# A change to a kernel

A Trainium2 kernel in Tile. Each change is traced through the code before it is run; then its result is given, and at the end why.

## The reference

~~~python
import jax, jax.numpy as jnp
from jax import lax
import numpy as np
D_MODEL = 1024
BATCH = 1
SEQ = 2048
DEPTH = 2
HEAD_DIM = 64
N_HEADS_A = D_MODEL // HEAD_DIM
WIDTH_A = N_HEADS_A * HEAD_DIM
N_Q_HEADS_B = D_MODEL // HEAD_DIM
N_KV_HEADS_B = 4
GROUP_B = N_Q_HEADS_B // N_KV_HEADS_B
WIDTH_B = N_Q_HEADS_B * HEAD_DIM
KV_WIDTH_B = N_KV_HEADS_B * HEAD_DIM
WINDOW = 128
Q_BLOCK = 128
ROT_DIM = HEAD_DIM // 4
ROPE_THETA = 500000.0
EPS = 1e-6
N_A_LAYERS = DEPTH // 2
N_B_LAYERS = DEPTH - N_A_LAYERS
kernel_name = "yoco_fox_swa_sink_hybrid"
def rmsnorm(x, g):
    xf = x.astype(jnp.float32)
    y = xf * lax.rsqrt(jnp.mean(xf * xf, axis=-1, keepdims=True) + EPS)
    return (y * g.astype(jnp.float32)).astype(x.dtype)
def partial_rope(x, positions):
    x_rot, x_pass = x[..., :ROT_DIM], x[..., ROT_DIM:]
    half = ROT_DIM // 2
    inv_freq = jnp.power(jnp.float32(ROPE_THETA), -jnp.arange(0, ROT_DIM, 2, dtype=jnp.float32) / ROT_DIM)
    ang = positions.astype(jnp.float32)[:, None] * inv_freq[None, :]
    cos = jnp.cos(ang)[None, :, None, :]
    sin = jnp.sin(ang)[None, :, None, :]
    xr = x_rot.astype(jnp.float32)
    x1, x2 = xr[..., :half], xr[..., half:]
    rot = jnp.concatenate([x1 * cos - x2 * sin, x1 * sin + x2 * cos], axis=-1)
    return jnp.concatenate([rot.astype(x.dtype), x_pass], axis=-1)
def fox_attention(q, k, v, log_f):
    b, s, h, d = q.shape
    nb = s // Q_BLOCK
    scale = HEAD_DIM ** -0.5
    c = jnp.cumsum(log_f, axis=1)
    c_k = jnp.transpose(c, (0, 2, 1))
    q_blocks = jnp.moveaxis(q.reshape(b, nb, Q_BLOCK, h, d), 1, 0)
    c_blocks = jnp.moveaxis(c_k.reshape(b, h, nb, Q_BLOCK), 2, 0)
    k_pos = jnp.arange(s)
    def block(args):
        idx, qi, ci = args
        logits = jnp.einsum('bqhd,bkhd->bhqk', qi, k, preferred_element_type=jnp.float32) * scale
        logits = logits + ci[..., :, None] - c_k[..., None, :]
        q_pos = idx * Q_BLOCK + jnp.arange(Q_BLOCK)
        causal = k_pos[None, :] <= q_pos[:, None]
        logits = jnp.where(causal, logits, -jnp.inf)
        p = jax.nn.softmax(logits, axis=-1)
        return jnp.einsum('bhqk,bkhd->bqhd', p.astype(v.dtype), v)
    out = lax.map(block, (jnp.arange(nb), q_blocks, c_blocks))
    return jnp.moveaxis(out, 0, 1).reshape(b, s, h, d)
def swa_sink_attention(q, k, v, sinks):
    b, s, hq, d = q.shape
    hkv = k.shape[2]
    g = hq // hkv
    nb = s // WINDOW
    scale = HEAD_DIM ** -0.5
    qb = q.reshape(b, nb, WINDOW, hkv, g, d)
    pad = ((0, 0), (WINDOW, 0), (0, 0), (0, 0))
    kb = jnp.pad(k, pad).reshape(b, nb + 1, WINDOW, hkv, d)
    vb = jnp.pad(v, pad).reshape(b, nb + 1, WINDOW, hkv, d)
    k_band = jnp.concatenate([kb[:, :-1], kb[:, 1:]], axis=2)
    v_band = jnp.concatenate([vb[:, :-1], vb[:, 1:]], axis=2)
    logits = jnp.einsum('bnqhgd,bnkhd->bnhgqk', qb, k_band, preferred_element_type=jnp.float32) * scale
    diff = (jnp.arange(WINDOW)[:, None] + WINDOW) - jnp.arange(2 * WINDOW)[None, :]
    in_window = (diff >= 0) & (diff < WINDOW)
    k_abs = jnp.arange(nb)[:, None] * WINDOW + jnp.arange(2 * WINDOW)[None, :] - WINDOW
    valid = in_window[None] & (k_abs >= 0)[:, None, :]
    logits = jnp.where(valid[None, :, None, None], logits, -jnp.inf)
    sink = jnp.broadcast_to(sinks.astype(jnp.float32).reshape(1, 1, hkv, g, 1, 1), logits.shape[:-1] + (1,))
    probs = jax.nn.softmax(jnp.concatenate([logits, sink], axis=-1), axis=-1)[..., :-1]
    out = jnp.einsum('bnhgqk,bnkhd->bnqhgd', probs.astype(v.dtype), v_band)
    return out.reshape(b, s, hq, d)
def setup_inputs(seed: int = 0) -> dict:
    key = jax.random.key(seed)
    ks = jax.random.split(key, 20)
    f32 = jnp.float32
    in_a = 3 * WIDTH_A + N_HEADS_A + WIDTH_A
    in_b = WIDTH_B + WIDTH_B
    return {
        "x": jax.random.normal(ks[0], (BATCH, SEQ, D_MODEL), f32),
        "positions": jnp.arange(SEQ, dtype=jnp.int32),
        "norm_a_g": 1.0 + 0.02 * jax.random.normal(ks[1], (N_A_LAYERS, D_MODEL), f32),
        "w_in_a": jax.random.normal(ks[2], (N_A_LAYERS, D_MODEL, in_a), f32) * D_MODEL ** -0.5,
        "b_forget": 3.0 + 0.1 * jax.random.normal(ks[3], (N_A_LAYERS, N_HEADS_A), f32),
        "qnorm_a_g": 1.0 + 0.02 * jax.random.normal(ks[4], (N_A_LAYERS, HEAD_DIM), f32),
        "knorm_a_g": 1.0 + 0.02 * jax.random.normal(ks[5], (N_A_LAYERS, HEAD_DIM), f32),
        "w_out_a": jax.random.normal(ks[6], (N_A_LAYERS, WIDTH_A, D_MODEL), f32) * WIDTH_A ** -0.5,
        "kv_norm_g": 1.0 + 0.02 * jax.random.normal(ks[7], (D_MODEL,), f32),
        "w_kv": jax.random.normal(ks[8], (D_MODEL, 2 * KV_WIDTH_B), f32) * D_MODEL ** -0.5,
        "knorm_b_g": 1.0 + 0.02 * jax.random.normal(ks[9], (HEAD_DIM,), f32),
        "norm_b_g": 1.0 + 0.02 * jax.random.normal(ks[10], (N_B_LAYERS, D_MODEL), f32),
        "w_in_b": jax.random.normal(ks[11], (N_B_LAYERS, D_MODEL, in_b), f32) * D_MODEL ** -0.5,
        "qnorm_b_g": 1.0 + 0.02 * jax.random.normal(ks[12], (N_B_LAYERS, HEAD_DIM), f32),
        "sinks": 0.5 * jax.random.normal(ks[13], (N_B_LAYERS, N_Q_HEADS_B), f32),
        "w_out_b": jax.random.normal(ks[14], (N_B_LAYERS, WIDTH_B, D_MODEL), f32) * WIDTH_B ** -0.5,
    }
def reference(x, positions, norm_a_g, w_in_a, b_forget, qnorm_a_g, knorm_a_g, w_out_a,
              kv_norm_g, w_kv, knorm_b_g, norm_b_g, w_in_b, qnorm_b_g, sinks, w_out_b):
    b, s, _ = x.shape
    h = x
    k_shared = None
    v_shared = None
    for layer in range(DEPTH):
        if layer < N_A_LAYERS:
            i = layer
            u = rmsnorm(h, norm_a_g[i])
            proj = u @ w_in_a[i]
            q, k, v, f_logit, gate = jnp.split(
                proj, [WIDTH_A, 2 * WIDTH_A, 3 * WIDTH_A, 3 * WIDTH_A + N_HEADS_A], axis=-1)
            q = rmsnorm(q.reshape(b, s, N_HEADS_A, HEAD_DIM), qnorm_a_g[i])
            k = rmsnorm(k.reshape(b, s, N_HEADS_A, HEAD_DIM), knorm_a_g[i])
            v = v.reshape(b, s, N_HEADS_A, HEAD_DIM)
            log_f = jax.nn.log_sigmoid((f_logit + b_forget[i]).astype(jnp.float32))
            o = fox_attention(q, k, v, log_f).reshape(b, s, WIDTH_A)
            h = h + (o * jax.nn.silu(gate)) @ w_out_a[i]
        else:
            if layer == N_A_LAYERS:
                u_kv = rmsnorm(h, kv_norm_g)
                k_s, v_s = jnp.split(u_kv @ w_kv, [KV_WIDTH_B], axis=-1)
                k_shared = partial_rope(rmsnorm(k_s.reshape(b, s, N_KV_HEADS_B, HEAD_DIM), knorm_b_g), positions)
                v_shared = v_s.reshape(b, s, N_KV_HEADS_B, HEAD_DIM)
            j = layer - N_A_LAYERS
            u = rmsnorm(h, norm_b_g[j])
            q, gate = jnp.split(u @ w_in_b[j], [WIDTH_B], axis=-1)
            q = partial_rope(rmsnorm(q.reshape(b, s, N_Q_HEADS_B, HEAD_DIM), qnorm_b_g[j]), positions)
            o = swa_sink_attention(q, k_shared, v_shared, sinks[j]).reshape(b, s, WIDTH_B)
            h = h + (o * jax.nn.silu(gate)) @ w_out_b[j]
    return h
_drawn_inputs = setup_inputs
def setup_inputs(seed=0):
    import zlib
    import numpy as np
    out = dict(_drawn_inputs(seed))
    spreads = {}
    factors = {'norm_a_g': 8.0,
     'b_forget': 4.541,
     'qnorm_a_g': 8.0,
     'knorm_a_g': 8.0,
     'kv_norm_g': 8.0,
     'knorm_b_g': 8.0,
     'norm_b_g': 8.0,
     'qnorm_b_g': 8.0,
     'sinks': 200.0}
    for name, (base, spread) in spreads.items():
        noise = np.random.default_rng([zlib.crc32(name.encode()), seed]).standard_normal(out[name].shape)
        drawn = base * np.exp(spread * noise) if base else spread * noise
        out[name] = __import__('jax').numpy.asarray(drawn.astype(out[name].dtype))
    for name, factor in factors.items():
        out[name] = (out[name] * factor).astype(out[name].dtype)
    return out
~~~

## The kernel

This version passes the check below. Parts that the changes do not touch are left out, as marked.

~~~python
import math
from contextlib import ExitStack
from functools import partial
import numpy as np
import concourse.bass as bass
import concourse.tile as tile
from concourse import mybir
from concourse._compat import with_exitstack
F32 = mybir.dt.float32
F32R = mybir.dt.float32r
BF16 = mybir.dt.bfloat16
I32 = mybir.dt.int32
AF = mybir.ActivationFunctionType
ALU = mybir.AluOpType
AX = mybir.AxisListType
PSUM = bass.MemoryType.PSUM
DRAM = bass.MemoryType.DRAM
P = 128
S = 2048
D = 1024
NTB = S // P
NDT = D // P
H = 16
HD = 64
NKV = 4
G = H // NKV
CH = 512
NCH = S // CH
EPS = 1e-6
NEG = -1e30
ROT = 16
THETA = 500000.0
V_LAG = 3
AHEAD = 13
SUM_LAG = 5
LOAD_AT = 5
PREP_AT = 6
FILL = 0.94
NORM_AHEAD = 2
QK_LAG = 1
JOBS_AT = (1, 4, 7, 10)
T_LAG_B = 3
V_LAG_B = 4
O_LAG_B = 8
B_AHEAD = 4
FEED_1 = 0
FEED_2 = 6
SLOTS = dict(big=8, st=4, wr=2, wh=9, wl=9, sq=2, qn=3, rot=1, ro1=1, ro2=2)
BANKS = dict(b2=3, pa=1, pb=1)
def r_(ap):
    return ap.bitcast(F32R)
def f_(ap):
    return ap.bitcast(F32)
class Trunk:
    def __init__(self, ctx, tc, a, out):
        self.ctx, self.tc, self.nc, self.a, self.out = ctx, tc, tc.nc, a, out
        dr = ctx.enter_context(tc.tile_pool(name="dram", bufs=1, space=DRAM))
        self.d = {
            name: dr.tile(shape, F32, name=name, tag=name)
            for name, shape in (
                ("qa", [H, P, S]),
                ("ka", [H, P, S]),
                ("va", [H, S, P]),
                ("ca", [2, H, S]),
                ("ma", [H * NCH, CH]),
                ("ut", [NCH, 2, NDT, P, CH]),
                ("wg", [NDT, P, 4, 2, 2, P]),
                ("gt", [D, S]),
                ("om", [D, S]),
                ("oc", [D, S]),
                ("rd", [H, S]),
                ("h1", [S, D]),
                ("qb", [H, P, S]),
                ("kb", [NKV, P, S]),
                ("vb", [NKV, S, P]),
                ("gtb", [D, S]),
            )
        }
        self.const = ctx.enter_context(tc.tile_pool(name="const", bufs=1))
        self.mem = ctx.enter_context(tc.tile_pool(name="mem", bufs=1))
        self.acc = ctx.enter_context(tc.tile_pool(name="acc", bufs=1, space=PSUM))
    def sb(self, tag, shape, dt=F32, bufs=None):
        return self.mem.tile(shape, dt, name=tag, tag=tag, bufs=bufs or SLOTS[tag])
    def ps(self, tag, shape):
        return self.acc.tile(shape, F32, name=tag, tag=tag, bufs=BANKS[tag])
    def constants(self):
        nc, cp, a = self.nc, self.const, self.a
        def select(view, src, pattern, base, cm, fill):
            nc.gpsimd.affine_select(
                out=view, in_=src, pattern=pattern, compare_op=ALU.is_ge,
                fill=fill, base=base, channel_multiplier=cm,
            )
        def tile_(name, shape, dt=F32):
            return cp.tile(shape, dt, name=name, tag=name)
        self.ones = tile_("ones", [P, P])
        nc.gpsimd.memset(self.ones, 1.0)
        self.tri = tile_("tri", [P, P])
        select(self.tri, self.ones, [[1, P]], 0, -1, 0.0)
        self.ident = tile_("ident", [P, P])
        select(self.ident, self.tri, [[-1, P]], 0, 1, 0.0)
        self.identb = tile_("identb", [P, P], BF16)
        nc.vector.tensor_copy(self.identb, self.ident)
        self.mask_s = tile_("mask_s", [P, 2 * P], BF16)
        nc.gpsimd.memset(self.mask_s[:, :P], NEG)
        nc.gpsimd.memset(self.mask_s[:, P:], 0.0)
        select(self.mask_s[:, P:], self.mask_s[:, P:], [[1, P]], 0, -1, NEG)
        self.band = tile_("band", [P, 2, P], BF16)
        nc.gpsimd.memset(self.band, 0.0)
        select(self.band[:, 0, :], self.band[:, 0, :], [[1, P]], -1, -1, NEG)
        select(self.band[:, 1, :], self.band[:, 1, :], [[-1, P]], 0, 1, NEG)
        self.loads = []
        warm = tile_("warm", [P, 1])
        nc.scalar.activation(warm, self.ones[:, :1], AF.Sqrt)
        def vector(name, n, views):
            t = tile_(name, [P, n])
            for rows, src in views:
                self.loads.append((t[rows], src))
            return t
        def column(name, src, n):
            return vector(name, n, [(slice(0, P), src.rearrange("(t p) -> p t", p=P))])
        def pair_column(name, src):
            col = src.rearrange("(p o) -> p o", o=1)
            return vector(name, 1, [(slice(0, HD), col), (slice(HD, P), col)])
        def row(name, src, n):
            return vector(name, n, [(slice(0, P), src.to_broadcast([P, n]))])
# ... lines 126 to 137 left out
    def load_vectors(self, loads):
        for t, src in loads:
            self.nc.sync.dma_start(out=t, in_=src, allow_slow_non_contiguous=True)
    def vectors(self):
        nc = self.nc
        self.load_vectors(self.loads[1:])
        for t in (self.g_qb, self.g_kb):
            for s in range(2):
                nc.vector.memset(t[s * HD : s * HD + ROT, :], 1.0)
        nc.vector.tensor_single_scalar(self.nsink, self.sink, -1.0, ALU.mult)
    def angles(self):
        nc, a = self.nc, self.a
        sh = [P, NTB, 8]
        pi = self.sb("sq", [P, NTB], I32)
        nc.sync.dma_start(
            out=pi, in_=a["positions"].rearrange("(t p) -> p t", p=P),
            allow_slow_non_contiguous=True,
        )
        pf = self.sb("qn", [P, NTB])
        nc.vector.tensor_copy(pf, pi)
        inv = np.power(
            np.float32(THETA), -np.arange(0, ROT, 2, dtype=np.float32) / np.float32(ROT)
        ).astype(np.float32)
        ang, k = self.sb("qn", sh), self.sb("sq", sh)
        for i in range(8):
            nc.vector.tensor_single_scalar(ang[:, :, i], pf, float(inv[i]), ALU.mult)
        magic = 12582912.0
        nc.vector.tensor_scalar(
            k, ang, float(np.float32(1.0 / (2.0 * math.pi))), magic, ALU.mult, ALU.add
        )
        nc.vector.tensor_single_scalar(k, k, magic, ALU.subtract)
# ... lines 169 to 171 left out
        for c in (c1, c2, c3):
            nc.vector.scalar_tensor_tensor(ang, k, -c, ang, ALU.mult, ALU.add)
        cst = self.const.tile([P, 2, NTB, 8], F32, name="cossin", tag="cossin")
        cs, sn = cst[:, 0], cst[:, 1]
# ... lines 176 to 178 left out
        nc.vector.tensor_tensor(cs, cs, sn, ALU.max)
        nc.vector.tensor_scalar(cs, cs, -1.0, float(np.float32(math.pi / 2)), ALU.mult, ALU.add)
        nc.scalar.activation(cst, cst, AF.Sin)
        self.cs, self.sn = cs, sn
    def rotary(self, g):
        nc = self.nc
        t = self.sb("rot", [P, 2, NTB, ROT])
        C, T = t[:, 0], t[:, 1]
        def gb(lo):
            return g[:, lo : lo + 8].unsqueeze(1).to_broadcast([P, NTB, 8])
        nc.vector.tensor_tensor(C[:, :, :8], self.cs, gb(0), ALU.mult)
        nc.vector.tensor_tensor(C[:, :, 8:], self.cs, gb(8), ALU.mult)
        nc.vector.scalar_tensor_tensor(T[:, :, :8], self.sn, -1.0, gb(8), ALU.mult, ALU.mult)
        nc.vector.tensor_tensor(T[:, :, 8:], self.sn, gb(0), ALU.mult)
        return C, T
    def flip(self, out, in_):
        self.nc.tensor.transpose(out, in_, self.ident)
    def rstd(self, sm, n, count):
        nc = self.nc
        ss, v, r, t = (sm[:, i, :n] for i in range(4))
        nc.vector.tensor_scalar(v, ss, 1.0 / count, EPS, ALU.mult, ALU.add)
        nc.scalar.activation(t, v, AF.Sqrt)
        nc.vector.reciprocal(r, t)
        nc.vector.tensor_tensor(t, r, r, ALU.mult)
        nc.vector.scalar_tensor_tensor(t, t, -0.5, v, ALU.mult, ALU.mult)
        nc.vector.scalar_tensor_tensor(r, t, 1.5, r, ALU.add, ALU.mult)
        return r
    def norm(self, src, tb, junk):
        nc = self.nc
        xt = self.sb(("st", "wr")[tb % 2], [P, D])
        nc.sync.dma_start(out=xt, in_=src[tb * P : (tb + 1) * P, :])
        sm = self.sb("sm", [P, 4, 8], bufs=4)
        nc.scalar.activation(
            junk, xt.rearrange("p (c t) -> p c t", t=P), AF.Square, accum_out=sm[:, 0, :1]
        )
        r = self.rstd(sm, 1, D)
        nc.vector.tensor_scalar(xt, xt, r, None, ALU.mult)
        return xt
    def norm_transpose(self, xt, uh, ul):
        nc = self.nc
        ps = self.ps("b2", [P, NDT, P])
        for dt in range(NDT):
            self.flip(ps[:, dt, :], xt[:, dt * P : (dt + 1) * P])
        nc.scalar.copy(uh, ps)
        nc.vector.tensor_tensor(ul, ps, f_(uh), ALU.subtract)
    def weights(self, src, c0, w, gain=None, extra=None, into=None):
        nc = self.nc
        hs, ls = [], []
        parts = [(c0, w, 0)] + ([(extra[0], extra[1], w)] if extra else [])
        tw = w + (extra[1] if extra else 0)
        for dt in range(NDT):
            if dt % 2 == 0:
# ... lines 231 to 239 left out
            if into is None:
                h = self.sb("wh", [P, CH], F32R)[:, :tw]
                lo = self.sb("wl", [P, CH], F32R)[:, :tw]
            else:
                h, lo = into(dt)
            if gain is None:
                nc.scalar.copy(h, raw)
                nc.vector.tensor_tensor(lo, raw, f_(h), ALU.subtract)
            else:
                g = gain[:, dt : dt + 1]
                nc.scalar.activation(h, raw, AF.Copy, scale=g)
# ... lines 251 to 254 left out
    def qk_norm(self, ps, nh, tb, rope):
        nc = self.nc
        pv = ps.rearrange("p (h d) -> p h d", d=HD)
        sq = self.sb("sq", [P, nh, HD])
# ... lines 259 to 264 left out
        if rope is not None:
            C, T = rope
            t1, t2 = self.sb("ro1", [P, nh, ROT]), self.sb("ro2", [P, nh, ROT])
            def bc(tab, lo, n):
                return tab[:, tb, lo : lo + n].unsqueeze(1).to_broadcast([P, nh, n])
# ... lines 270 to 274 left out
    def qk_transpose(self, qn, nh, gain, stage, t0, tag):
        nc = self.nc
        np_ = nh // 2
        tps = self.ps(tag, [P, np_, P])
        qf = qn.rearrange("p h d -> p (h d)")
        for j in range(np_):
            self.flip(tps[:, j, :], qf[:, j * P : (j + 1) * P])
        hv, lv = (s[:, :, t0 : t0 + P] for s in stage)
        nc.scalar.activation(r_(hv), tps, AF.Copy, scale=gain)
        nc.vector.scalar_tensor_tensor(r_(lv), tps, gain, hv, ALU.mult, ALU.subtract)
    def qk_store(self, stage, dst, p0, np_, t0, w, hi_first):
        view = dst.rearrange("(p s) r t -> s r p t", s=2)
        for which, t in enumerate(stage):
            r0 = 0 if hi_first == (which == 0) else HD
            for s in range(2):
                self.nc.sync.dma_start(
                    out=view[s, r0 : r0 + HD, p0 : p0 + np_, t0 : t0 + w],
                    in_=t[s * HD : (s + 1) * HD],
                )
    def v_tile(self, ps, nh, dst):
        nc = self.nc
        st = self.sb("sq" if nh <= 4 else "st", [P, nh, P])
        pv = ps.rearrange("p (h d) -> p h d", d=HD)
        nc.scalar.copy(r_(st[:, :, :HD]), pv)
        nc.vector.tensor_tensor(r_(st[:, :, HD:]), pv, st[:, :, :HD], ALU.subtract)
        nc.sync.dma_start(out=dst, in_=st)
    def to_row(self, m, dram, row):
        nc = self.nc
        nc.sync.dma_start(
            out=dram.rearrange("(j q) -> q j", q=P), in_=f_(m), allow_slow_non_contiguous=True
        )
        nc.sync.dma_start(out=f_(row), in_=dram.rearrange("(o n) -> o n", o=1))
# ... lines 307 to 309 left out
        def parts(tb):
            ch, t0 = divmod(tb * P, CH)
            if ch not in uh:
                uh[ch] = self.sb("big", [P, NDT, CH], F32R)
                ul[ch] = self.sb("big", [P, NDT, CH], F32R)
            return (u[ch][:, :, t0 : t0 + P] for u in (uh, ul))
        def upto(n):
            while done[1] < min(n, NTB):
                while done[0] < min(done[1] + 2, NTB):
                    _, junk = parts(done[0])
                    ready.append(self.norm(src, done[0], junk))
                    done[0] += 1
                self.norm_transpose(ready.pop(0), *parts(done[1]))
                done[1] += 1
        return upto, uh, ul
    def projections(self, normed, groups, later=None, pre=None, hook=None):
# ... lines 326 to 330 left out
        SW = 2 * P
        stages = {}
        z = None
        def finish(q, qn, tb):
            t0 = (tb * P) % SW
            np_ = q["nh"] // 2
            if t0 == 0:
                stages[0] = tuple(self.sb("st", [P, np_, SW]) for _ in range(2))
            self.qk_transpose(qn, q["nh"], q["gain"], stages[0], t0, ("pa", "pb")[tb % 2])
            if t0 + P == SW:
                self.qk_store(
                    stages[0], q["dst"], q["p0"], np_, tb * P - t0, SW, q["hi_first"]
                )
# ... lines 344 to 346 left out
            def spill_u(ch, k, c0):
                t = (uh, ul)[k]
                c = slice(c0, c0 + NDT // 2)
                tc.keep_in_program_order(
                    nc.sync.dma_start(
                        out=spill[ch, k, c].rearrange("c p t -> p c t"), in_=f_(t[ch][:, c])
                    )
                )
            def split_w(dt):
                g = gain[:, dt : dt + 1]
                raw, hi, lo = (self.sb("st", [P, D]) for _ in range(3))
                nc.sync.dma_start(out=raw, in_=wg[dt * P : (dt + 1) * P, cg : cg + D])
                nc.scalar.activation(r_(hi), raw, AF.Copy, scale=g)
                nc.vector.scalar_tensor_tensor(r_(lo), raw, g, hi, ALU.mult, ALU.subtract)
                for k, t in enumerate((hi, lo)):
                    nc.sync.dma_start(
                        out=wsplit[:, :, dt // 2, k, dt % 2, :].rearrange("f p x -> p f x"),
                        in_=t.rearrange("p (f x) -> p f x", x=P),
                    )
# ... lines 366 to 370 left out
        for gi, grp in enumerate(groups):
            x2 = grp.get("extra")
            n = grp["n"] + (x2[1] if x2 else 0)
            W = self.weights(grp["w"], grp["c0"], grp["n"], grp["gain"], x2)
# ... lines 375 to 378 left out
            if "gate" in grp:
                f0, dst = grp["gate"]
                for ch in range(NCH):
                    for ft in range(CH // P):
                        if hook is not None and gi == len(groups) - 1:
                            hook(ch * (CH // P) + ft)
                        ps = self.ps("b2", [P, CH])
                        for dt in range(NDT):
                            for i, (k, u) in enumerate(((0, uh), (0, ul), (1, uh))):
                                nc.tensor.matmul(
                                    ps, W[k][dt][:, ft * P : (ft + 1) * P], u[ch][:, dt, :],
                                    start=(dt == 0 and i == 0),
                                    stop=(dt == NDT - 1 and i == 2),
                                )
                        sg = self.sb("st", [P, CH])
                        nc.scalar.activation(sg, ps, AF.Silu)
                        fr = f0 + ft * P
# ... lines 396 to 399 left out
            q, v = grp.get("qk"), grp.get("v")
            rope = self.rotary(q["rope"]) if q and "rope" in q else None
            late = []
            for tb in range(NTB):
                norm(tb + NORM_AHEAD)
                if gi and tb in JOBS_AT and jobs:
                    jobs.pop(0)()
                us = slice(tb % 4 * P, (tb % 4 + 1) * P)
                ps = self.ps("b2", [P, CH])
                for dt in range(NDT):
                    for i, (u, k) in enumerate(((uh, 0), (uh, 1), (ul, 0))):
                        nc.tensor.matmul(
                            ps[:, :n], u[tb // 4][:, dt, us], W[k][dt],
                            start=(dt == 0 and i == 0), stop=(dt == NDT - 1 and i == 2),
                        )
                if len(late) > QK_LAG:
                    late.pop(0)()
                if q is not None:
                    c0 = q["c0"]
                    qn = self.qk_norm(ps[:, c0 : c0 + q["nh"] * HD], q["nh"], tb, rope)
                    late.append(partial(finish, q, qn, tb))
                if grp.get("forget"):
                    if z is None:
                        z = self.sb("rot", [P, NTB, H])
                    nc.vector.tensor_tensor(z[:, tb, :], ps[:, n - H : n], self.bf, ALU.add)
                if v is not None:
                    self.v_tile(
                        ps[:, v["c0"] : v["c0"] + v["nh"] * HD], v["nh"],
# ... lines 428 to 435 left out
    def forget(self, z):
        nc = self.nc
        sh = [P, NTB, H]
        e, u = self.sb("sq", sh), self.sb("sq", sh)
        d, r = self.sb("qn", sh), self.sb("qn", sh)
        nc.vector.tensor_single_scalar(e, z, -1.0, ALU.mult)
        nc.vector.tensor_tensor(e, e, z, ALU.min)
        nc.scalar.activation(e, e, AF.Exp)
        nc.vector.tensor_single_scalar(u, e, 1.0, ALU.add)
        nc.vector.scalar_tensor_tensor(d, u, -1.0, e, ALU.add, ALU.subtract)
        nc.vector.reciprocal(r, u)
        nc.vector.tensor_tensor(d, d, r, ALU.mult)
# ... lines 448 to 451 left out
        inb, tot = self.ps("pa", sh), self.ps("pb", sh)
        nc.tensor.matmul(inb.rearrange("p t h -> p (t h)"), self.tri, flat, start=True, stop=True)
        nc.tensor.matmul(tot.rearrange("p t h -> p (t h)"), self.ones, flat, start=True, stop=True)
        nc.vector.memset(e[:, 0, :], 0.0)
        for tb in range(1, NTB):
            nc.vector.tensor_tensor(e[:, tb, :], tot[:, tb - 1, :], e[:, tb - 1, :], ALU.add)
        nc.vector.tensor_tensor(z, inb, e, ALU.add)
        sc = -float(HD) ** 0.5
        for ch in range(NCH):
# ... lines 461 to 463 left out
            trf = tr.rearrange("h j t -> h (j t)")
            hl = self.sb("st", [H, 2, CH])
            nc.scalar.activation(r_(hl[:, 0, :]), trf, AF.Copy, scale=sc)
            nc.vector.scalar_tensor_tensor(
# ... lines 468 to 473 left out
    def attention_a(self):
        nc, d = self.nc, self.d
        kbt, qbt = self.sb("big", [P, 2, S], F32R), self.sb("big", [P, 2, S], F32R)
        for i in range(2):
            nc.gpsimd.memset(f_(kbt[64:67, i, :]), -1.0)
            nc.gpsimd.memset(f_(qbt[64:67, i, :]), 1.0)
        pht, plt = self.sb("big", [P, 4, 1024], F32R), self.sb("big", [P, 4, 1024], F32R)
        mask_m = self.sb("rot", [P, 1024], BF16)
        nc.gpsimd.memset(mask_m, 0.0)
        nc.gpsimd.affine_select(
            out=mask_m[:, -P:], in_=mask_m[:, -P:], pattern=[[-1, P]], compare_op=ALU.is_ge,
            fill=NEG, base=0, channel_multiplier=1,
        )
        heads, state = {}, {}
        units = [(h, ch) for h in range(H) for ch in range(NCH)]
        steps = [(u, p) for u, (h, ch) in enumerate(units) for p in range(2 * ch + 2)]
        per_head = len(steps) // H
        def load(h):
            kb, qb = kbt[:67, h % 2, :], qbt[:67, h % 2, :]
            nc.sync.dma_start(out=f_(kb[:HD, :]), in_=d["ka"][h, HD:, :])
            nc.sync.dma_start(out=f_(kb[64:66, :]), in_=d["ca"][:, h, :])
            nc.sync.dma_start(out=f_(qb[:HD, :]), in_=d["qa"][h, :HD, :])
            kq = self.sb("big", [P, 2, S], F32R)
            nc.sync.dma_start(out=f_(kq[:, 0, :]), in_=d["ka"][h])
            nc.sync.dma_start(out=f_(kq[:, 1, :]), in_=d["qa"][h])
            if h % 2 == 0:
                v2 = self.sb("big", [P, 2, NTB, P], F32R)
            else:
                v2 = heads[h - 1][5]
            v = v2[:, h % 2]
            nc.sync.dma_start(out=f_(v), in_=d["va"][h].rearrange("(n p) e -> p n e", p=P))
            heads[h] = (kq[:, 0, :], kb, kq[:, 1, :], qb, v, v2)
        def sums(u):
            h, ch = units[u]
            acc = state.pop(u)[0]
            ps = self.ps("b2", [P, 4, P])
            for j in range(4):
                self.flip(ps[:, j, :], acc[:, j * P : (j + 1) * P])
            sm = self.sb("rc", [P, 4], bufs=4)
            nc.vector.tensor_reduce(sm, ps, AX.X, ALU.add)
            nc.vector.reciprocal(sm, sm)
            nc.sync.dma_start(
# ... lines 516 to 518 left out
        def max_pieces(h, ch):
            kb, qb = heads[h][1], heads[h][3]
            parts = 1 if ch < 2 else 2
            tiles = {}
            def piece(j, part):
                if "m" not in tiles:
                    tiles["m"] = self.sb("m", [P, 4], F32R, bufs=3)
                    if parts == 2:
                        tiles["mt"] = self.sb("mt", [P, 4, 2], bufs=3)
                m, mt = tiles["m"], tiles.get("mt")
                i = ch * 4 + j
                w = (i + 1) * P // parts
                k0 = part * w
                nb = 1 if w <= 512 else 2
                wb = w // nb
                ps = self.ps("b2", [P, 2, 512])
                for b in range(nb):
                    nc.tensor.matmul(
                        ps[:, b, :wb], qb[:66, i * P : (i + 1) * P],
                        kb[:66, k0 + b * wb : k0 + (b + 1) * wb],
                        start=True, stop=True,
                    )
                o = m[:, j : j + 1] if parts == 1 else mt[:, j, part : part + 1]
                lg = ps[:, :nb, :wb]
                if part == parts - 1:
                    mask = mask_m[:, 1024 - w :].rearrange("p (b k) -> p b k", b=nb)
                    nc.vector.tensor_tensor_reduce(
                        out=lg, in0=lg, in1=mask, scale=1.0, scalar=NEG,
                        op0=ALU.add, op1=ALU.max, accum_out=f_(o),
                    )
                else:
                    nc.vector.reduce_max(o, lg, axis=AX.XY)
                if j == 3 and part == parts - 1:
                    if parts == 2:
                        nc.vector.tensor_tensor(m, mt[:, :, 0], mt[:, :, 1], ALU.max)
                    self.to_row(
                        m, d["ma"][h * NCH + ch], qb[66:67, ch * CH : (ch + 1) * CH]
                    )
            return [partial(piece, j, part) for j in range(4) for part in range(parts)]
        def blocks(ch, p):
            if p < 2 * ch:
                return [(2 * p, 0, 512, 0), (2 * p + 1, 0, 512, 512)]
            if p == 2 * ch:
                return [(2 * p, 0, 512, 0), (2 * p + 1, 128, 384, 512)]
            return [(2 * p, 256, 256, 0), (2 * p + 1, 256, 256, 256)]
        def scores(n, u, p):
            h, ch = units[u]
            ka, kb, qa, qb, v, _ = heads[h]
            ps = self.ps("b2", [P, 1024])
            bl = blocks(ch, p)
            diag, last = p >= 2 * ch, p > 2 * ch
            for n_, (k, q0, w, off) in enumerate(bl):
                qs = slice(ch * CH + q0, ch * CH + q0 + w)
                ks = slice(k * P, (k + 1) * P)
                o = ps[:, off : off + w]
                nc.tensor.matmul(o, ka[:, ks], qa[:, qs], start=not (last and n_), stop=False)
                nc.tensor.matmul(o, kb[:, ks], qb[:, qs], start=False, stop=not diag)
            if diag:
                for n_, (k, q0, w, off) in enumerate(bl):
                    mk = self.mask_s if last and n_ else self.mask_s[:, P:]
                    nc.tensor.matmul(
                        ps[:, off : off + mk.shape[1]], self.identb, mk,
                        start=False, stop=not last or n_ == 1,
                    )
            tw = bl[1][3] + bl[1][2]
            pf = self.sb("st", [P, 1024])
            ph, pl = pht[:, n % 4, :], plt[:, n % 4, :]
            nc.scalar.activation(pf[:, :tw], ps[:, :tw], AF.Exp, scale=HD**-0.5)
            nc.scalar.copy(ph[:, :tw], pf[:, :tw])
            nc.vector.tensor_tensor(pl[:, :tw], pf[:, :tw], f_(ph[:, :tw]), ALU.subtract)
            if p == 0:
                state[u] = [self.sb("qn", [P, CH]), None]
            acc = state[u][0]
            if p == 0 and ch > 0:
                nc.gpsimd.tensor_tensor(acc, pf[:, :512], pf[:, 512:], ALU.add)
            elif p == 0:
                nc.gpsimd.tensor_copy(acc[:, :P], pf[:, :P])
                nc.gpsimd.tensor_tensor(acc[:, P:], pf[:, P:512], pf[:, 512:896], ALU.add)
            else:
                for k, q0, w, off in bl:
                    if p > 2 * ch and off:
                        q0, w, off = q0 + P, w - P, off + P
                    a_ = acc[:, q0 : q0 + w]
                    nc.gpsimd.tensor_tensor(a_, a_, pf[:, off : off + w], ALU.add)
            return (u, p, ph, pl)
        def values(item):
            u, p, ph, pl = item
            h, ch = units[u]
            v = heads[h][4]
            if p == 0:
                state[u][1] = self.ps("pa", [P, CH])
            pv = state[u][1]
            last = p == 2 * ch + 1
            for n_, (k, q0, w, off) in enumerate(blocks(ch, p)):
                for i, src in enumerate((ph, pl)):
                    nc.tensor.matmul(
                        pv[:, q0 : q0 + w], v[:, k, :], src[:, off : off + w],
                        start=(p == 0 and n_ == 0 and i == 0),
                        stop=(last and n_ == 1 and i == 1),
                    )
            if last:
                ov = self.sb("sq", [P, CH])
                nc.scalar.copy(ov, pv)
                rows, cols = slice(h * HD, (h + 1) * HD), slice(ch * CH, (ch + 1) * CH)
                nc.sync.dma_start(out=d["om"][rows, cols], in_=ov[:HD, :])
                nc.sync.dma_start(out=d["oc"][rows, cols], in_=ov[HD:, :])
        def gate():
            for ch in range(NCH):
                us = []
                for dt in range(NDT):
                    us.append([self.sb(t, [P, CH], F32R) for t in ("wh", "wl")])
                    for k in range(2):
                        nc.sync.dma_start(out=f_(us[dt][k]), in_=d["ut"][ch, k, dt])
                for ft in range(NDT):
                    ps = self.ps("pb", [P, CH])
                    for dt in range(NDT):
                        if dt % 4 == 0:
                            w = self.sb("wr", [P, 2, 2, 2, P], F32R)
                            nc.sync.dma_start(
                                out=f_(w), in_=d["wg"][ft, :, dt // 2 : dt // 2 + 2]
                            )
                        for i, (wk, uk) in enumerate(((0, 0), (0, 1), (1, 0))):
                            nc.tensor.matmul(
                                ps, w[:, dt // 2 % 2, wk, dt % 2, :], us[dt][uk],
                                start=(dt == 0 and i == 0), stop=(dt == NDT - 1 and i == 2),
                            )
                            yield
                    g = self.sb("sq", [P, CH])
                    nc.scalar.copy(g, ps)
                    nc.sync.dma_start(
                        out=d["gt"][ft * P : (ft + 1) * P, ch * CH : (ch + 1) * CH], in_=g
                    )
        pieces, done, loaded = [], 0, 0
        def more_pieces(n):
            nonlocal loaded
            while len(pieces) < n and loaded < H:
                load(loaded)
                for ch in range(NCH):
                    pieces.extend(max_pieces(loaded, ch))
                loaded += 1
        more_pieces(1)
        per = len(pieces)
        filler, fed, total = gate(), 0, NCH * NDT * NDT * 3
        y, prepared = None, 0
        def prepare():
            nonlocal y, prepared
            if y is None:
                y = tuple(self.sb("big", [P, NDT, CH], F32R) for _ in range(2))
            tiles = [self.sb(t, [P, CH]) for t in ("wh", "wl", "wh", "wl")]
            self.gated(0, prepared, y, tiles)
            prepared += 1
        pending, due = [], []
        for n, (u, p) in enumerate(steps):
            h, ch = units[u]
            if n % per_head == LOAD_AT and h + 1 < H:
                more_pieces(len(pieces) + 1)
            target = per * (n + AHEAD + 1) // per_head + 1
            while done < min(target, len(pieces)):
                pieces[done]()
                done += 1
            pending.append(scores(n, u, p))
            if len(pending) > V_LAG:
                values(pending.pop(0))
            if p == 2 * ch + 1:
                due.append((n + SUM_LAG, u))
            while due and due[0][0] <= n:
                sums(due.pop(0)[1])
            want = total * (n + 1) // (FILL * len(steps))
            while fed < want:
                next(filler, None)
                fed += 1
            at = n - (H - 1) * per_head
            if at >= PREP_AT and at % 2 == 0 and prepared < NDT - 1:
                prepare()
        for item in pending:
            values(item)
        for _ in filler:
            pass
        for _, u in due:
            sums(u)
        while prepared < NDT:
            prepare()
        return y
    def second_half(self, w):
        bigs = [self.sb("big", [P, 4, 2, CH], F32R) for _ in range(2)]
        return self.weights(
            w, CH, CH, into=lambda p: (bigs[p // 4][:, p % 4, 0, :], bigs[p // 4][:, p % 4, 1, :])
        )
    def gated(self, ch, p, y, tiles):
        nc, d = self.nc, self.d
        rows, cols = slice(p * P, (p + 1) * P), slice(ch * CH, (ch + 1) * CH)
        m, k, g, rb = tiles
        nc.sync.dma_start(out=m, in_=d["om"][rows, cols])
        nc.sync.dma_start(out=k, in_=d["oc"][rows, cols])
        nc.sync.dma_start(out=g, in_=d["gt"][rows, cols])
        for s in range(2):
            h = 2 * p + s
            nc.sync.dma_start(
                out=rb[s * HD : (s + 1) * HD, :],
                in_=d["rd"][h : h + 1, cols].to_broadcast([HD, CH]),
            )
        nc.gpsimd.tensor_tensor(m, m, k, ALU.add)
        nc.scalar.activation(g, g, AF.Silu)
        nc.vector.tensor_tensor(m, m, rb, ALU.mult)
        nc.vector.tensor_tensor(m, m, g, ALU.mult)
        yh, yl = y
        nc.scalar.copy(yh[:, p, :], m)
        nc.vector.tensor_tensor(yl[:, p, :], m, f_(yh[:, p, :]), ALU.subtract)
    def gated_tiles(self):
        mk, gr = self.sb("st", [P, 2, CH]), self.sb("st", [P, 2, CH])
        return mk[:, 0], mk[:, 1], gr[:, 0], gr[:, 1]
    def out_a(self, w, res, dst, first, norm):
        nc = self.nc
        W = None
        for ch in range(NCH):
            y = first if ch == 0 else tuple(self.sb("big", [P, NDT, CH], F32R) for _ in range(2))
            for p in range(NDT if ch else 0):
                self.gated(ch, p, y, self.gated_tiles())
            if W is None:
                W = self.weights(w, 0, CH), self.second_half(w)
            for nh in range(2):
                ns = slice(nh * CH, (nh + 1) * CH)
                for tb in range(4):
                    t0 = ch * CH + tb * P
                    ts_ = slice(tb * P, (tb + 1) * P)
                    xr = self.sb("qn", [P, CH])
                    nc.sync.dma_start(out=xr, in_=res[t0 : t0 + P, ns])
                    ps = self.ps("b2", [P, CH])
                    for p in range(NDT):
                        for i, (k, j) in enumerate(((0, 0), (0, 1), (1, 0))):
                            nc.tensor.matmul(
                                ps, y[k][:, p, ts_], W[nh][j][p],
                                start=(p == 0 and i == 0), stop=(p == NDT - 1 and i == 2),
                            )
                    nc.vector.tensor_tensor(xr, ps, xr, ALU.add)
                    nc.sync.dma_start(out=dst[t0 : t0 + P, ns], in_=xr)
                    if ch == NCH - 1 and tb % 2:
                        norm(2 * nh + tb // 2 + 1)
    def attention_b(self, w_out, res, dst):
        nc, d = self.nc, self.d
        units = [(i, g) for i in range(NTB) for g in range(NKV)]
        N = len(units)
        blk, st = {}, {}
        def load(i):
            k0 = max(i - 1, 0) * P
            w = (i + 1) * P - k0
            ts_ = slice(i * P, (i + 1) * P)
            t = self.sb("big", [P, 4 * 1024], F32R)
            qa = t[:, : H * P].rearrange("p (h q) -> p h q", q=P)
            ka = t[:, H * P : H * P + NKV * 256].rearrange("p (g k) -> p g k", k=256)
            k2 = t[:, H * P + NKV * 256 :].rearrange("p (g k) -> p g k", k=256)
            v = self.sb("qn", [P, NKV, P], F32R)
            g = msg[:, 2 + i % 2, :].rearrange("p (c t) -> p c t", t=P)
            kd = d["kb"][:, :, k0 : k0 + w]
            nc.sync.dma_start(out=f_(qa), in_=d["qb"][:, :, ts_].rearrange("h r t -> r h t"))
            nc.sync.dma_start(out=f_(ka[:, :, :w]), in_=kd.rearrange("g r t -> r g t"))
            nc.sync.dma_start(
# ... lines 776 to 780 left out
        def scores(u):
            i, g = units[u]
            if g == 0:
                load(i)
            ka, k2, qa, v, _, w = blk[i]
            ps = self.ps("b2", [P, G, 2 * P])
            for h in range(G):
                nc.tensor.matmul(
                    ps[:, h, :w], qa[:, g * G + h, :], ka[:, g, :w], start=True, stop=False
                )
                nc.tensor.matmul(
                    ps[:, h, :w], qa[HD:, g * G + h, :], k2[HD:, g, :w], start=False, stop=True
                )
            ms = msg[:, u % 2, :].rearrange("p (h k) -> p h k", k=2 * P)
            mx = self.sb("mx", [P, G], bufs=6)
            mask = self.band.rearrange("p b k -> p (b k)")[:, 2 * P - w :]
            for h in range(G):
                nc.vector.tensor_tensor_reduce(
                    out=ms[:, h, :w], in0=ps[:, h, :w], in1=mask, scale=1.0, scalar=NEG,
                    op0=ALU.add, op1=ALU.max, accum_out=mx[:, h : h + 1],
                )
            nm, es, rs = (self.sb(x, [P, G], bufs=6) for x in ("nm", "es", "rs"))
            hs = slice(g * G, (g + 1) * G)
            nc.vector.scalar_tensor_tensor(
                nm, mx, -(HD**-0.5), self.nsink[:, hs], ALU.mult, ALU.min
            )
            nc.vector.tensor_tensor(es, nm, self.sink[:, hs], ALU.add)
            nc.scalar.activation(es, es, AF.Exp)
            pf = self.sb("st", [P, G, 2 * P])
            for h in range(G):
                nc.scalar.activation(
                    pf[:, h, :w], ms[:, h, :w], AF.Exp, bias=nm[:, h : h + 1],
                    scale=HD**-0.5, accum_out=rs[:, h : h + 1],
                )
            nc.vector.tensor_tensor(rs, rs, es, ALU.add)
            nc.vector.reciprocal(rs, rs)
            nc.gpsimd.tensor_tensor(
                pf[:, :, :w], pf[:, :, :w], rs.unsqueeze(2).to_broadcast([P, G, w]), ALU.mult
            )
            st[u] = pf
        def weights_t(u):
            i, g = units[u]
            nb = blk[i][5] // P
            pf = st[u]
            ps = self.ps("b2", [P, 2, G, P])
            for b in range(nb):
                for h in range(G):
                    self.flip(ps[:, b, h, :], pf[:, h, b * P : (b + 1) * P])
            ph, pl = (
                php[:, 2 * k + u % 2, :].rearrange("p (b h q) -> p b h q", b=2, h=G)
                for k in range(2)
            )
            nc.scalar.copy(ph[:, :nb], ps[:, :nb])
            nc.vector.tensor_tensor(pl[:, :nb], ps[:, :nb], f_(ph[:, :nb]), ALU.subtract)
            st[u] = (ph, pl)
        def values(u):
            i, g = units[u]
            ph, pl = st.pop(u)
            nb = blk[i][5] // P
            pv = self.ps("pa", [P, G, P])
            for b in range(nb):
                v = blk[i - nb + 1 + b][3]
                for n_, src in enumerate((ph, pl)):
                    nc.tensor.matmul(
                        pv.rearrange("p h q -> p (h q)"), v[:, g, :],
                        src[:, b].rearrange("p h q -> p (h q)"),
                        start=(b == 0 and n_ == 0), stop=(b == nb - 1 and n_ == 1),
                    )
            t = self.sb("wr", [P, 8, P])
            cr, y = t[:HD, :G, :], t[:, G : G + G // 2, :]
            nc.scalar.copy(cr, pv[HD:])
            for s in range(2):
                nc.vector.tensor_tensor(
                    y[s * HD : (s + 1) * HD], pv[:HD, s::2, :], cr[:, s::2, :], ALU.add
                )
            pr = slice(g * G // 2, (g + 1) * G // 2)
            nc.gpsimd.tensor_tensor(y, y, blk[i][4][:, pr, :], ALU.mult)
            yh, yl = yt[:, i % 2, 0, pr, :], yt[:, i % 2, 1, pr, :]
            nc.scalar.copy(yh, y)
            nc.vector.tensor_tensor(yl, y, f_(yh), ALU.subtract)
        W = [None, self.second_half(w_out)]
# ... lines 862 to 865 left out
        def project():
            for i in range(NTB):
                rows = slice(i * P, (i + 1) * P)
                for nh in range(2):
                    ns = slice(nh * CH, (nh + 1) * CH)
                    xr = self.sb("sq", [P, CH])
                    nc.sync.dma_start(out=xr, in_=res[rows, ns])
                    ps = self.ps("pb", [P, CH])
                    for p in range(NDT):
                        for n_, (y, k) in enumerate(((0, 0), (0, 1), (1, 0))):
                            nc.tensor.matmul(
                                ps, yt[:, i % 2, y, p, :], W[nh][k][p],
                                start=(p == 0 and n_ == 0), stop=(p == NDT - 1 and n_ == 2),
                            )
                            if n_ == 2 and p == NDT - 1:
                                nc.vector.tensor_tensor(xr, ps, xr, ALU.add)
                                nc.sync.dma_start(out=dst[rows, ns], in_=xr)
                            yield
        filler, fed, total = project(), 0, NTB * 2 * NDT * 3
        def feed(n):
            nonlocal fed
            while fed < min(n, total):
                next(filler, None)
                fed += 1
# ... lines 890 to 905 left out
    def layer_a(self):
        a, d = self.a, self.d
        x, w = a["x"][0], a["w_in_a"][0]
        def group(c0, heads, extra=None, **parts):
            return dict(w=w, c0=c0, n=heads * HD, gain=self.g_a, extra=extra, **parts)
        def q_(h0, nh, c0=0):
            return dict(nh=nh, gain=self.g_qa, dst=d["qa"], p0=h0 // 2, hi_first=True, c0=c0)
        def k_(h0, nh):
            return dict(nh=nh, gain=self.g_ka, dst=d["ka"], p0=h0 // 2, hi_first=False, c0=0)
        def v_(h0, nh):
            return dict(c0=0, nh=nh, h0=h0, dst=d["va"])
# ... lines 917 to 961 left out
        def hook(n):
            if n == NTB - 8 or n >= NTB - B_AHEAD:
                next(steps)
# ... lines 965 to 968 left out
def yoco_kernel(ctx: ExitStack, tc: tile.TileContext, a: dict, out: bass.AP):
    t = Trunk(ctx, tc, a, out)
    t.constants()
    t.layer_b(t.layer_a())
_INS = [
# ... lines 974 to 976 left out
def kernel(**inputs):
# ... lines 978 to 981 left out
    for name in _INS:
        v = np.ascontiguousarray(inputs[name])
        arrays[f"in_{name}"] = v
        a[name] = nc.dram_tensor(
            f"in_{name}", v.shape, mybir.dt.from_np(v.dtype), kind="ExternalInput"
        ).ap()
    out = nc.dram_tensor("out_h", (1, S, D), F32, kind="ExternalOutput").ap()
# ... lines 989 to 993 left out
~~~

## The check

Each version is built for the chip and then run in the instruction-level simulator with its race detector on. The run must end, and the outputs must be finite and agree with the reference within bounds. A version can fail by a data race, a semaphore race, a deadlock, NaN or inf, wrong values, a read of memory that it has not written, or a refusal by the build. The simulator fills memory that was never written with NaN and refuses most reads of bytes that still belong to an earlier tile. Tile gives a tile its slot at its first write; tiles of one tag take their slots in the order in which the code first writes them, while other ready work may be reordered; a deadlock over slots is found when the kernel is built.

## Change 1, to the kernel above

~~~diff
--- before.py
+++ after.py
@@ -30,7 +30,7 @@
 NEG = -1e30
 ROT = 16
 THETA = 500000.0
-V_LAG = 3
+V_LAG = 2
 AHEAD = 13
 SUM_LAG = 5
 LOAD_AT = 5
@@ -561,6 +561,11 @@
             if p == 2 * ch:
                 return [(2 * p, 0, 512, 0), (2 * p + 1, 128, 384, 512)]
             return [(2 * p, 256, 256, 0), (2 * p + 1, 256, 256, 256)]
+        def causal(t, pattern, base):
+            nc.gpsimd.affine_select(
+                out=t, in_=t, pattern=pattern, compare_op=ALU.is_ge, fill=0.0, base=base,
+                channel_multiplier=-1,
+            )
         def scores(n, u, p):
             h, ch = units[u]
             ka, kb, qa, qb, v, _ = heads[h]
@@ -572,18 +577,17 @@
                 ks = slice(k * P, (k + 1) * P)
                 o = ps[:, off : off + w]
                 nc.tensor.matmul(o, ka[:, ks], qa[:, qs], start=not (last and n_), stop=False)
-                nc.tensor.matmul(o, kb[:, ks], qb[:, qs], start=False, stop=not diag)
-            if diag:
-                for n_, (k, q0, w, off) in enumerate(bl):
-                    mk = self.mask_s if last and n_ else self.mask_s[:, P:]
-                    nc.tensor.matmul(
-                        ps[:, off : off + mk.shape[1]], self.identb, mk,
-                        start=False, stop=not last or n_ == 1,
-                    )
+                nc.tensor.matmul(o, kb[:, ks], qb[:, qs], start=False, stop=not last or n_ == 1)
             tw = bl[1][3] + bl[1][2]
             pf = self.sb("st", [P, 1024])
             ph, pl = pht[:, n % 4, :], plt[:, n % 4, :]
             nc.scalar.activation(pf[:, :tw], ps[:, :tw], AF.Exp, scale=HD**-0.5)
+            if diag:
+                if last:
+                    causal(pf[:, :P], [[1, P]], 0)
+                    causal(pf[:, 2 * P : 4 * P], [[1, 2 * P]], -P)
+                else:
+                    causal(pf.rearrange("p (b q) -> p b q", b=2)[:, :, :P], [[0, 2], [1, P]], 0)
             nc.scalar.copy(ph[:, :tw], pf[:, :tw])
             nc.vector.tensor_tensor(pl[:, :tw], pf[:, :tw], f_(ph[:, :tw]), ALU.subtract)
             if p == 0:
~~~

### Trace

1. The diff in order.
 a. `V_LAG` 3 to 2: `values` runs one step sooner. It touches the `pht`/`plt` slots `n % 4`, `pa`, `v`, `state`.
 b. `causal`: a new in-place GpSimd `affine_select` with fill 0.0 and multiplier -1.
 c. The second matmul's `stop` changes, and the `identb`/`mask_s` matmuls that added NEG into `b2` go away.
 d. After Exp, diagonal steps call `causal` on `pf` (tag `st`), before the `ph` copy.

2. `V_LAG`. `pending` holds scores n, n-1, n-2 when `len(pending) > 2`, so `values` takes n-2. Its slot is (n-2) % 4, which n+2 rewrites: at n=0 slot 0, read at n=2, rewritten at n=4. Does `sums` pop `state[u]` too soon? The last step of u is at n; `values` runs at n+2 and `due` fires at n+5. `state[u][1]` is therefore used before the pop. At the tail, `for item in pending: values(item)` precedes the remaining `due`. For `pa`, `state[u][1] = self.ps("pa", ...)` is still made at p == 0, after the previous unit's `last` copied its tile out, because items remain in order. Loads at `LOAD_AT` = 5 of a head come when the previous head's last values (two steps late) are already issued. Nothing is held longer than before.

3. PSUM flags. Non-last diagonal, ch=0, p=0: blocks (0,0,512,0) and (1,128,384,512). Columns 0..511 are one bank and 512..895 the next. Each has `start=True` on the first matmul and `stop = not last = True` on the second. Last, p=1: (2,256,256,0) and (3,256,256,256), both in one bank. Block 0 starts, its second matmul has stop False. Block 1 has `start=not (last and n_)` = False, on columns 256..511 whose bits were cleared by block 0's start. The Trainium skill's PSUM page says that a matmul without the first flag overwrites where the bit is clear; then `kb/qb` adds, with `stop=True`. The sums are right. A middle unit, ch=2, p=2, non-diagonal: stop is True as before.

4. Geometry of `causal`. Non-last: `pf` as [P, 2, 512], `[:, :, :P]` covers columns 0..127 and 512..639. Block k=4ch at q0=0: keep q - partition >= 0. Block k=4ch+1 at q0=128: same expression. The pattern [[0,2],[1,P]] with base 0 gives it for both. Last: block 4ch+2 starts at q 256, so columns 0..127 are its diagonal, base 0. Block 4ch+3 has columns 256..511 starting at q 256, one tile before its keys. `[[1, 2P]]` with base -P keeps j - 128 - partition >= 0, so columns 256..383 are all zero and 384..511 are triangular. This matches what `mask_s` in full did. ch=3, p=6 and 7 have the same offsets.

5. Are the bytes written? tw is 896 (512+384) or 512. Columns 512..639 and 256..511 lie under tw. Exp writes before the select through the same tile `pf`. The operand is fp32 in SBUF on GpSimd, not PSUM, so the engine rule holds. The next readers, `nc.scalar.copy(ph...)`, the DVE subtract and the `acc` adds on GpSimd, depend on the selected bytes in the tracked tile, so Tile orders them. The GpSimd adds that follow a GpSimd select use the same partitions per core. Removed matmuls read only constants; `mask_s` and `identb` simply become unused here.

6. What does Exp now see? Formerly NEG was added in PSUM, so masked entries were exp(-huge) = 0. Now Exp runs over all `ps[:, :tw]`, future keys included, and the select comes after. Row 66 subtracts a maximum (`kbt` row 66 is -1.0, `qb[66:67]` receives m). Which maximum? `max_pieces` covers `w = (i + 1) * P // parts` keys and adds `mask_m` whose last P columns hold NEG where the key index exceeds the partition. So m is the maximum over causal keys only. Future keys are not bounded by it.

7. Size of the excess. `qnorm_a_g` and `knorm_a_g` are near 1 and multiplied by 8, so after rmsnorm each q and k has length about 8 * sqrt(64) = 64. The scaled logit is 64*64/8 = 512 times the cosine. For 64 dimensions the cosine's spread is about 1/8, so logits spread by about 64. fp32 exp overflows above about 88.7. Head h, query 0: the only causal key is 0, so m is one draw of spread 64. The diagonal block computes keys 1..127 for this query, whose largest is about 2.5 spreads, 160. The excess is near 160 on a typical head, giving exp(160), beyond fp32, hence inf. The forget term c_q - c_k for k > q is non-negative, since log_f <= 0, so it only raises these entries. With 16 heads and many early queries in block 0, overflow is practically certain. In late blocks, e.g. i=15, m covers about 2000 keys (about 3.3 spreads, 210), and excess above 88 is rare; that does not undo the first block.

8. Does the inf survive? `affine_select` with fill 0.0 chooses rather than multiplies, as the passing `constants` uses it to place values. If it selects, `ph`, `pl` and `acc` get 0.0 and the output would be finite and correct. All overflowing entries are future keys and lie in the selected-away triangles or the 256..383 strip: step 4 covers each. Causal entries have exponent about <= 0. So the output itself may be clean, but `pf`, written by `nc.scalar.activation(pf[:, :tw], ...)`, holds inf on the way, at n=0 already. A check that rejects inf on the way meets it at that instruction.

9. Correction on possible alternatives. If the select were evaluated arithmetically, inf * 0 would give NaN, again the same class. No reading gives finite but wrong values.

10. Weighing. Slots, flags, mask geometry and ordering close. The remaining fault is Exp over logits that the causal maximum does not bound, on the first diagonal step of head 0. The forecast is an inf met on the way; the one route to a pass is a check that looks only at outputs and a true select.

Verdict before the run: it produces NaN or inf (chance of passing: 23 in 100).

### Result

The version produced NaN or inf.

~~~text
NonfiniteError: dt.float32@b2_5765_set:[[1024, 128], [1, 896]]_acted has 42 nonfinite elements, 0.03662109375%
~~~

## Trying a fix

Steps 6 and 7 found it: `b2_5765` is the `ps` tile, 896 is `tw` of a non-last diagonal step, and 42 of 128 x 896 Exp results overflow. A repair must bound future-key logits before Exp; `causal` still zeroes them afterwards.

~~~diff
--- before.py
+++ after.py
@@ -582,4 +582,6 @@
             pf = self.sb("st", [P, 1024])
             ph, pl = pht[:, n % 4, :], plt[:, n % 4, :]
+            if diag:
+                nc.vector.tensor_single_scalar(ps[:, :tw], ps[:, :tw], 512.0, ALU.min)
             nc.scalar.activation(pf[:, :tw], ps[:, :tw], AF.Exp, scale=HD**-0.5)
             if diag:
~~~

The minimum caps raw logits at 512, so Exp sees at most 64 after the scale and stays finite. Causal logits lie near or below zero, because the subtracted maximum covers them, so the cap leaves them alone; the select then zeroes the rest. The new in-place VectorE pass reads and writes fp32 PSUM over two banks, as `max_pieces` already does. The remaining risk is a fault in the select's pattern that the overflow hid. Chance of passing: 88 in 100.

The patched version passed the check.

The pass confirms that bounding the logits before Exp removes the overflow and that `causal` then masks correctly; it does not confirm how the select treats inf, and the patched version was not run on a chip. The patch cures the fault and keeps the change whole. It gives up a direct path from the matmuls to Exp: a VectorE pass comes between. Capping only the columns that `causal` selects would also do.

## Why change 1 failed

The deciding rule is the checker's, read from the message: nonfinite elements of an activation's result are refused, even where later code would overwrite them. Before the change, the NEG matmuls lowered the future keys' logits before Exp, so a maximum over causal keys was enough.

On a chip, harm is unlikely: every future-key element is filled with 0.0 before `ph`, `pl` and `acc` read it. That rests on `affine_select` choosing rather than multiplying; not run.

The trace in hindsight. Steps 6 and 7 decided it and hold. Step 8's "at n=0 already" is not confirmed: the width fits the `p == 2 * ch` step of any chunk or head. The result settles step 10's doubt whether only outputs are inspected: the result of the activation is. Step 9's question of how the select treats inf stays open, since the first run stopped earlier and the patched version gives the select finite values. Step 7's "practically certain" was an estimate from random draws; the run bears out the overflow itself. The patched version keeps the slots, flags and geometry of steps 2 to 5 and passed, which bears out their closures.

To carry over. When a mask moves from before an exponential to after it, check whether the subtracted maximum also covers the masked entries. If it covers only the kept ones, put the largest excess of a masked scaled logit over that maximum, for the test inputs, against fp32 exp's limit near 88.7, because the checker refuses inf in an intermediate.
